# A change to a kernel

A Trainium2 kernel in raw Bass. Each change is traced through the code before it is run; then its result is given, and at the end why.

## The inputs

From the reference program:

~~~python
D_MODEL = 1024
BATCH = 1
SEQ = 256
DEPTH = 2
BLOCK = 128
EPS = 1e-6
NEG = -1e30
MLA_HEADS = 8
MLA_Q_RANK = 256
MLA_KV_RANK = 128
MLA_NOPE = 64
MLA_ROPE = 32
MLA_V = 64
MLA_WIDTH = MLA_HEADS * MLA_V
ROPE_THETA = 10000.0
SWA_HEADS = 8
SWA_KV_HEADS = 2
SWA_GROUP = SWA_HEADS // SWA_KV_HEADS
SWA_HEAD_DIM = 64
SWA_WINDOW = 128
SWA_WIDTH = SWA_HEADS * SWA_HEAD_DIM
SWA_KV_WIDTH = SWA_KV_HEADS * SWA_HEAD_DIM
DIFF_HEADS = 4
DIFF_HEAD_DIM = 64
DIFF_WIDTH = DIFF_HEADS * 2 * DIFF_HEAD_DIM
REL_BUCKETS = 32
REL_MAX_DIST = 128
REL_HEADS = SWA_HEADS + DIFF_HEADS
N_BRANCH = 3
IN_SPLITS = (MLA_Q_RANK, MLA_KV_RANK, MLA_ROPE, MLA_WIDTH,
             SWA_WIDTH, SWA_KV_WIDTH, SWA_KV_WIDTH, SWA_WIDTH,
             DIFF_WIDTH, DIFF_WIDTH, DIFF_WIDTH, DIFF_WIDTH,
             N_BRANCH * D_MODEL)
IN_COLS = sum(IN_SPLITS)
DEPTH_2 = 1
GRID_W = 64
CTX_LEN = 256
NA_HEAD_DIM = 64
N_NA_HEADS = (D_MODEL // 2) // NA_HEAD_DIM
NA_WIN_H = 8
NA_WIN_W = 16
def setup_inputs(seed=0):
    out = dict(first_inputs(seed))
    for name, value in second_inputs(seed + 1).items():
        if name != "x":
            out[name + "_2"] = value
    return out
def setup_inputs(seed=0):
    import zlib
    import numpy as np
    out = dict(_drawn_inputs(seed))
    spreads = {}
    factors = {'g_q': 2.696, 'sink': 8.0, 'g_post2_2': 4.34, 'na_rpb_2': 7.704}
    for name, (base, spread) in spreads.items():
        noise = np.random.default_rng([zlib.crc32(name.encode()), seed]).standard_normal(out[name].shape)
        drawn = base * np.exp(spread * noise) if base else spread * noise
        out[name] = jnp.asarray(drawn.astype(out[name].dtype))
    for name, factor in factors.items():
        out[name] = (out[name] * factor).astype(out[name].dtype)
    return out
~~~

## The kernel

This version passes the check below. Parts that the changes do not touch are left out, as marked.

~~~python
from contextlib import ExitStack
import math
import numpy as np
import concourse.bass as bass
from concourse import mybir
ALU = mybir.AluOpType
ACT = mybir.ActivationFunctionType
F32 = mybir.dt.float32
U32 = mybir.dt.uint32
AX_X = mybir.AxisListType.X
P = 128
D = 1024
S = 256
KT = D // P
TT = S // P
LAYERS = 2
EPS = 1e-6
NEG = -1e30
SPLIT = dict(cq=256, ckv=128, kr=32, za=512, qb=512, kb=128, vb=128, zb=512, qc=512, kc=512, vc=512, zc=512, g=3 * D)
COL, _o = {}, 0
for _k, _n in SPLIT.items():
    COL[_k] = _o
    _o += _n
IN_COLS = _o
MLA_H, NOPE, ROPE, VD = 8, 64, 32, 64
QK = NOPE + ROPE
BAND = 3 * P
REL = 512
SLOT = 4 * 512
RING = 6
MRING = 12
def layer_loads():
    loads = []
    def chunk(name, rows, c0, w):
        for r in range(0, rows, 512):
            loads.append((name, r, min(4, (rows - r) // P), c0, w))
# ... lines 37 to 56 left out
LOADS = layer_loads()
NLOAD = len(LOADS)
# ... lines 59 to 99 left out
JOBS = layer_jobs()
NJOB = len(JOBS)
BANKS = 3
assert NJOB % BANKS == 0, NJOB
FIRST_FILL = next(n for n, j in enumerate(JOBS) if j[0] == "z")
FIRST_WO = next(n for n, j in enumerate(JOBS) if j[0] == "wo")
JOB_OF = {}
for _n, _j in enumerate(JOBS):
    JOB_OF[_j[0], _j[1]] = _n
LAST_USER = {}
# ... lines 110 to 112 left out
UNITS = [("swa", h, 0) for h in range(8)] + [("diff", h, c) for h in range(4) for c in range(2)] + [("mla", h, 0) for h in range(8)]
NU = len(UNITS)
TURN = {}
# ... lines 116 to 118 left out
NTURN = len(TURN)
TICKS = NU + 1
def fill_jobs(t):
    n = FIRST_WO - FIRST_FILL
    return range(FIRST_FILL + t * n // TICKS, FIRST_FILL + (t + 1) * n // TICKS)
def tile_of(u):
    kind, h, _ = UNITS[u]
    if kind == "swa":
        return h // 2, h % 2 == 1
    if kind == "diff":
        return 4 + h, True
    return 8 + h // 2, h % 2 == 1
def pv_after(tile):
    return 2 * (tile + 1) if tile < 4 else 8 + tile - 3 if tile < 8 else 12 + 2 * (tile - 7)
def turns_upto(u):
    return sum(1 for x in TURN if x <= u)
def rotation(n, half):
    r = np.zeros((n, n), np.float32)
    for b in range(0, n, 2 * half):
        for i in range(half):
            r[b + i, b + half + i] = -1.0
            r[b + half + i, b + i] = 1.0
    return r.T.copy()
def bucket(rel):
    n = np.abs(rel)
    nf = np.maximum(n, 1).astype(np.float32)
    large = 8 + (np.log(nf / np.float32(8)) / np.float32(math.log(16.0)) * np.float32(8)).astype(np.int32)
    return np.where(rel > 0, 16, 0) + np.where(n < 8, n, np.minimum(large, 15))
# ... lines 147 to 189 left out
CONST, NCONST = {}, []
# ... lines 191 to 196 left out
def t5_onehot():
    rel = np.arange(REL) - 255
    b = bucket(rel)
    out = np.zeros((33, REL), np.float32)
    out[b, np.arange(REL)] = 1.0
    out[32] = np.where(np.abs(rel) <= 128, 0.0, NEG)
    return out
def na_onehot():
    qc, kc = np.arange(64)[:, None], np.arange(64)[None, :]
    dc = np.clip(kc - qc + 15, 0, 30)
    w0 = np.clip(qc - 8, 0, 48)
    out = np.zeros((32, 64, 64), np.float32)
    inside = (kc >= w0) & (kc < w0 + 16)
    out[np.where(inside, dc, 0), qc, kc] = inside
    out[31] = np.where(inside, 0.0, NEG)
    return out.reshape(32, 4096)
# ... lines 213 to 216 left out
NLV = _o
# ... lines 218 to 221 left out
NVV = _o
class Signal:
    def __init__(self, sem, per=0, base=0):
        self.sem, self.per, self.base, self.l, self.n = sem, per, base, 0, 0
    def enter(self, l):
        self.l, self.n = l, 0
    def at(self, l, k):
        assert not isinstance(l, int) or l * self.per + k + self.base > 0, "a wait that has nothing to wait for"
        assert isinstance(l, int) or k + self.base > 0, "a wait that may be against zero"
        return l * self.per + k + self.base
    def up(self):
        self.n += 1
        return 1
    def last(self):
        return self.at(self.l, self.n)
NA_H, HG_H, CH = 8, 4, 32
NCHUNK = 2 * S // CH
IN2 = {k: 512 * i for i, k in enumerate(("qn", "kn", "vn", "qh", "zf", "zb", "ih", "gh"))}
def second_loads():
    loads = []
    for c in range(12):
        for r in (0, 512):
            loads.append(("w_mod_2", r, 4, 512 * c, 512))
    for c in IN2.values():
        for r in (0, 512):
            loads.append(("w_in_2", r, 4, c, 512))
    for c in range(2):
        for r in (0, 512):
            loads.append(("w_out_2", r, 4, 512 * c, 512))
    return loads
LOADS2 = second_loads()
# ... lines 253 to 282 left out
JOB2 = {(j[0], j[1]): n for n, j in enumerate(JOBS2)}
LAST2 = {i: n for n, j in enumerate(JOBS2) for i in j[2]}
# ... lines 285 to 287 left out
def fill2(t):
    n = AFTER_FILL2 - FILL2
    return range(FILL2 + t * n // TICKS2, FILL2 + (t + 1) * n // TICKS2)
def chunk_at(d, p):
    return p if d == 0 else (7 - p if p < 8 else 23 - p)
NE, CAP, FF = 16, 32, 2752
HALF = FF // 2
PIECE = [(0, 512), (512, 512), (1024, HALF - 1024)]
DT = -(-HALF // P)
GROUP = P // CAP
MLOAD = 24 + 12
def down_tiles(i):
    return [(j, min(P, HALF - j * P)) for j in (2 * i, 2 * i + 1) if j < DT]
def blocks_kernel(nc, A, out):
    scr_t5 = nc.dram_tensor("t5_rows", (12, P, REL), F32, kind="Internal").ap()
    scr_na = nc.dram_tensor("na_rows", (120, 4096), F32, kind="Internal").ap()
    with ExitStack() as ctx:
        arena = ctx.enter_context(nc.sbuf_tensor("arena", [P, 53200], F32))
        psum = ctx.enter_context(nc.psum_tensor("banks", [P, 8, 512], F32))
        def sem(name):
            return ctx.enter_context(nc.semaphore(name))
        mark = [0]
        def take(n, at=None):
            if at is None:
                at = mark[0]
                mark[0] += n
                assert mark[0] <= 53200, mark[0]
            return arena[:, at:at + n]
        ring = take(RING * SLOT).rearrange("p (s n) -> p s n", s=RING)
        q0 = mark[0]
        G = take(24 * S)
        hT = take(8 * S)
# ... lines 320 to 341 left out
        E = take(3 * 512)
# ... lines 343 to 348 left out
        def C(name):
            later, a, b = CONST[name]
            return (cst2 if later else cst)[:, a:b]
        def V(name, i=0, n=None):
            a, b = VV[name]
            return vv[:, a + i:(b if n is None else a + i + n)]
        def L(name, i=0, n=None):
            a, b = LV[name]
            return lv[:, a + i:(b if n is None else a + i + n)]
        def view(t, a, b):
            return t.rearrange("p (a b) -> p a b", a=a, b=b)
        ident, ones = C("ident"), C("ones")
        xv, xnv = view(x, 2, D), view(xn, 2, D)
        Gv, hTv, zv = view(G, 24, S), view(hT, 8, S), view(zs, 12, S)
        MR = G[:, 0:3 * D]
# ... lines 364 to 370 left out
        NAH = arena[:, q0 + 24 * S:q0 + 24 * S + 4096]
        EN = G[:, 0:4096]
        T5 = E[:, 0:REL]
        T5S = E[:, REL:2 * REL]
        TAB = th[:, 0:12 + 120]
        ss, ms, rs = small[:, 0:2], small[:, 2:4], small[:, 4:6]
        AB = small[:, 8:40]
# ... lines 378 to 388 left out
        SB = [psum[:, 3, :], psum[:, 4, :]]
        TB, OB, MB = psum[:, 5, :], psum[:, 6, :], psum[:, 7, :]
        OBv = view(OB, 2, S)
        ring_full = [sem(f"ring_full{i}") for i in range(RING)]
        job_done = Signal(sem("product_done"), NJOB)
# ... lines 394 to 429 left out
        def enter(name, l):
            for s_ in by_engine[name]:
                s_.enter(l)
        def leave(name):
            for s_ in by_engine[name]:
                if s_.per and s_ is not job_done:
                    assert s_.n == s_.per, (s_.sem.name if hasattr(s_.sem, "name") else s_, name, s_.n, s_.per)
        def made(l, j):
            return (l + 1) * NJOB + j + 1
        def reader(j):
            return bank_read[j % BANKS].sem
        def free(l, j):
            return bank_read[j % BANKS].at(l, j // BANKS)
        def taken(l, j):
            return bank_read[j % BANKS].at(l, j // BANKS + 1)
        def dram(name, l, r, k, c0, w):
            return A[name][bass.ds(l, 1), r:r + k * P, c0:c0 + w].rearrange("o (k p) c -> p (o k) c", p=P)
        block = ctx.enter_context(nc.Block())
        @block.sync
        def _(sp):
            sp.sem_inc(job_done.sem, NJOB)
            for s_ in (*bank_read, misc_read, x_done, pt_done):
                sp.sem_inc(s_.sem, s_.base)
            with sp.Fori(0, LAYERS) as l:
                for i, (name, r, k, c0, w) in enumerate(LOADS):
                    if i < RING:
                        sp.wait_ge(job_done.sem, l * NJOB + LAST_USER[i - RING + NLOAD] + 1)
                    else:
                        sp.wait_ge(job_done.sem, (l + 1) * NJOB + LAST_USER[i - RING] + 1)
                    s_ = i % RING
                    sp.dma_start(view(ring[:, s_, 0:k * w], k, w), dram(name, l, r, k, c0, w)).then_inc(ring_full[s_], 16)
# ... lines 461 to 475 left out
                def slot(i):
                    if i not in waited:
                        waited.add(i)
                        pe.wait_ge(ring_full[i % RING], 16 * (l * (NLOAD // RING) + i // RING + 1))
                    _, _, k, _, w = LOADS[i]
                    return view(ring[:, i % RING, 0:k * w], k, w)
                def pair(b, i0, c0, rhs, rows=P):
                    for i in range(2):
                        for kt in range(8):
                            w = slot(i0 + kt // 4)[:, kt % 4, c0 + i * P:c0 + i * P + P]
                            mm = pe.matmul(b[:, i * S:i * S + S], w, rhs[:, kt, :], start=kt == 0, stop=kt == 7)
                    return mm
                def one(outp, i0, cols, rhs):
                    for kt in range(8):
                        mm = pe.matmul(outp, cols(slot(i0 + kt // 4)[:, kt % 4, :]), rhs[:, kt, :], start=kt == 0, stop=kt == 7)
                    return mm
# ... lines 492 to 596 left out
                def turn(u):
                    n = TURN[u]
                    pe.wait_ge(pn_done.sem, pn_done.at(l, u + 1))
                    pe.wait_ge(pt_done.sem, pt_done.at(l, n))
                    for kt in range(2):
                        for t in range(2):
                            mm = pe.transpose(TB[:, kt * S + t * P:kt * S + t * P + P],
                                              Ev[:, u % 3, t * S + kt * P:t * S + kt * P + P], ident)
                    mm.then_inc(t_done.sem, t_done.up())
                def values(u):
                    kind, h, _ = UNITS[u]
                    n, (m, _) = TURN[u], tile_of(u)
                    pe.wait_ge(pt_done.sem, pt_done.at(l, n + 1))
                    if m >= 2:
                        pe.wait_ge(o_read.sem, o_read.at(l, m - 1))
                    rows = slice(0, P) if kind == "diff" else slice(64 * (h % 2), 64 * (h % 2) + 64)
                    for kt in range(2):
                        v_ = (vbv[:, kt, 64 * (h // 4):64 * (h // 4) + 64] if kind == "swa" else
                              vcv[:, kt, h * P:h * P + P] if kind == "diff" else vmv[:, kt, h * 64:h * 64 + 64])
                        mm = pe.matmul(OBv[rows, m % 2, :], v_, pTv[:, n % 2, kt * S:kt * S + S], start=kt == 0, stop=kt == 1)
                    mm.then_inc(pv_done.sem, pv_done.up())
# ... lines 618 to 698 left out
                def copy_job(j, outp, inp, func=ACT.Copy, **kw):
                    act.wait_ge(job_done.sem, made(l, j))
                    nc.scalar.activation(outp, inp, func, **kw).then_inc(reader(j), 1)
# ... lines 702 to 744 left out
                def softmax_exp(u):
                    kind, h, c = UNITS[u]
                    act.wait_ge(mx_ready.sem, mx_ready.at(l, u + 1))
                    for t in range(2):
                        src = SB[u % 2][:, t * S:t * S + S] if kind == "mla" else Ev[:, u % 3, t * S:t * S + S]
                        ins = nc.scalar.activation(Ev[:, u % 3, t * S:t * S + S], src, ACT.Exp, bias=nmx[:, u % 3, t:t + 1],
                                                   scale=QK ** -0.5 if kind == "mla" else 1.0,
                                                   accum_out=den[:, u % 3, t:t + 1])
                    if kind == "swa":
                        ins = nc.scalar.activation(esink[:, u % 3, :], nmx[:, u % 3, :], ACT.Exp,
                                                   bias=L("sink", h, 1), scale=1.0)
                    ins.then_inc(exp_done.sem, exp_done.up())
# ... lines 757 to 796 left out
        def _(pool):
            pool.wait_ge(const_in, 32)
            minus_half = C("half")
            with pool.Fori(0, LAYERS) as l:
                enter("pool", l)
                def root(k, outp, inp):
                    pool.wait_ge(ms_ready.sem, ms_ready.at(l, k))
                    nc.gpsimd.tensor_tensor(outp, inp, minus_half[:, 0:inp.shape[1]], ALU.pow).then_inc(rs_ready.sem, rs_ready.up())
                root(1, rs, ms)
                root(2, rs4, ms4)
                for h in range(4):
                    if h >= 1:
                        pool.wait_ge(misc_done.sem, misc_done.at(l, 4 + 2 * (h - 1)))
                    root(3 + h, drs, dms)
                root(7, rs, ms)
                leave("pool")
        @block.vector
        def _(dve):
# ... lines 815 to 834 left out
            with dve.Fori(0, LAYERS) as l:
# ... lines 836 to 897 left out
                R = slice(NOPE, QK)
# ... lines 899 to 975 left out
                for t in range(TICKS):
# ... lines 977 to 979 left out
                    if t >= 11 and (t - 11) % 2 == 0 and (t - 11) // 2 < 4:
                        h = (t - 11) // 2
                        dve.wait_ge(misc_done.sem, misc_done.at(l, 3 + 2 * h))
                        if h >= 1:
                            dve.wait_ge(rs_ready.sem, rs_ready.at(l, 2 + h))
                        nc.vector.tensor_scalar(dms, MB[:, 0:2], EPS, None, ALU.add).then_inc(ms_ready.sem, ms_ready.up())
                    if t >= 12 and (t - 12) % 2 == 0 and (t - 12) // 2 < 4:
                        h = (t - 12) // 2
                        dve.wait_ge(misc_done.sem, misc_done.at(l, 4 + 2 * h))
                        nc.vector.tensor_tensor(zv[:, 4 + h, :], zv[:, 4 + h, :], MB[:, 0:S], ALU.mult).then_inc(misc_read.sem, misc_read.up())
                    for j in fill_jobs(t):
                        kind, n, _ = JOBS[j]
# ... lines 992 to 1009 left out
                for n in range(12):
                    j = JOB_OF["wo", n]
                    br, i2 = divmod(n, 4)
                    dve.wait_ge(job_done.sem, made(l, j))
                    if n == 0:
                        for i in range(12):
# ... lines 1016 to 1018 left out
                    if br == 0:
                        nc.vector.scalar_tensor_tensor(hT[:, a], gsl, 1.0, bank[j % BANKS], ALU.add, ALU.mult).then_inc(reader(j), 1)
                    else:
                        nc.vector.scalar_tensor_tensor(th[:, 0:512], gsl, 1.0, bank[j % BANKS], ALU.add, ALU.mult).then_inc(v_own.sem, v_own.up())
                        dve.wait_ge(v_own.sem, v_own.last())
                        dve.wait_ge(reader(JOB_OF["wo", n - 4]), taken(l, JOB_OF["wo", n - 4]))
                        nc.vector.tensor_tensor(hT[:, a], hT[:, a], th[:, 0:512], ALU.add).then_inc(reader(j), 1)
                        dve.wait_ge(reader(j), taken(l, j))
                for n in range(4):
                    j = JOB_OF["wout", n]
                    c, t = divmod(n, 2)
                    dve.wait_ge(job_done.sem, made(l, j))
                    nc.vector.tensor_copy(xnv[:, t, 512 * c:512 * c + 512], bank[j % BANKS]).then_inc(reader(j), 1)
                dve.wait_ge(ss_ready.sem, ss_ready.at(l, 3))
# ... lines 1033 to 1045 left out
        def at(a, n):
            return arena[:, a:a + n]
# ... lines 1048 to 1053 left out
        GH = qcT
        m2 = [b2]
        def take2(n):
            a = m2[0]
            m2[0] += n
            return at(a, n)
        G2 = take2(D)
        mix = take2(8 * S)
        vna = take2(2048)
        nab = take2(4096)
        EZ = take2(4096)
        qh = take2(1024)
        assert m2[0] <= b2 + 14848 - 162
        KK = [at(q0, 2048), at(q0 + 2048, 2048)]
        QD = [at(q0 + 4096, 1024), at(q0 + 5120, 1024)]
        KC = at(q0 + 6144, 4096)
        Kb, CS = KC[:, 0:2048], KC[:, 2048:4096]
        Vbd = [KC[:, 0:2048], KC[:, 2048:4096]]
        KD = [nab[:, 0:1024], nab[:, 1024:2048]]
        SX = [nab[:, 2048:3072], nab[:, 3072:4096]]
        KTb = vna[:, 0:1024]
        ST = vna[:, 1024:1536]
        AT = EZ[:, 0:2048]
        HG = EZ[:, 2048:3072]
        qT2v, qR2v, kzrv, kzcv = view(qT2, 4, S), view(qR2, 4, S), view(kzr, 8, S), view(kzc, 8, S)
        hcTv, cxv, mixv = view(hcT, 8, S), view(cx, 2, D), view(mix, 8, S)
        vnav, Vnv, GHv = view(vna, 4, 512), view(Vn, 4, 512), view(GH, 2, 512)
        nabv = nab.rearrange("p (t h k) -> p t h k", t=2, h=8)
        EZv = EZ.rearrange("p (d h t) -> p d h t", d=2, h=4)
        qhv = view(qh, 4, S)
        KKv, QDv, KDv = [view(a, 4, 512) for a in KK], [view(a, 4, S) for a in QD], [view(a, 4, S) for a in KD]
        Vbdv = [a.rearrange("p (t c v) -> p t c v", t=4, c=4) for a in Vbd]
        SXv = [view(a, 8, P) for a in SX]
        STv = ST.rearrange("p (d i v) -> p d i v", d=2, i=2)
        HGv = view(HG, 2, 512)
        rawk = E[:, 0:1024]
        OT = [TB, OB]
        sm2 = take(160, at=b2 + 14848 - 162)
        ss4 = s4
        mc2 = sm2[:, 0:64].rearrange("p (a b) -> p a b", a=32)
        AB1 = [sm2[:, 64:80], sm2[:, 80:96]]
        AB2 = sm2[:, 96:112]
        lb = sm2[:, 112:132]
        msn, rsn = sm2[:, 132:140], sm2[:, 140:148]
        nm2, dn2, rd2 = sm2[:, 148:151], sm2[:, 151:154], sm2[:, 154:157]
# ... lines 1099 to 1115 left out
        xd2 = Signal(sem("x_updated_2"))
        L2 = LAYERS
        def bank2(j):
            return bank[j % BANKS]
        @block.sync
        def _(sp):
            for i, (name, r, k, c0, w) in enumerate(LOADS2):
                if i < RING:
                    sp.wait_ge(job_done.sem, L2 * NJOB + LAST_USER[i - RING + NLOAD] + 1)
                else:
                    sp.wait_ge(job_done.sem, (L2 + 1) * NJOB + LAST2[i - RING] + 1)
                s_ = i % RING
                src = A[name][0, r:r + k * P, c0:c0 + w].rearrange("(k p) c -> p k c", p=P)
                sp.dma_start(view(ring[:, s_, 0:k * w], k, w), src).then_inc(ring_full[s_], 16)
        @block.tensor
        def _(pe):
            waited = set()
            def slot(i):
                if i not in waited:
                    waited.add(i)
                    pe.wait_ge(ring_full[i % RING], 16 * (L2 * (NLOAD // RING) + i // RING + 1))
                _, _, k, _, w = LOADS2[i]
                return view(ring[:, i % RING, 0:k * w], k, w)
            def job(j):
# ... lines 1140 to 1157 left out
                elif kind in ("cT", "xT2", "xT3"):
                    pe.wait_ge(xn2.sem, xn2.at(0, {"cT": 2, "xT2": 2, "xT3": 3}[kind]))
                    src = cxv if kind == "cT" else xnv
                    for i in range(2):
# ... lines 1162 to 1281 left out
        def _(act):
            act.wait_ge(x_done.sem, x_done.at(LAYERS, 0))
            act.dma_start(cst2, A["consts2"]).then_inc(cst2_in, 16)
            for j in range(12):
                act.wait_ge(job_done.sem, made(L2, j))
                nc.scalar.copy(MR2[:, 512 * j:512 * j + 512], bank2(j)).then_inc(reader(j), 1)
                if j == 0:
# ... lines 1289 to 1306 left out
            def out_job(j, outp, inp, func=ACT.Copy, **kw):
                act.wait_ge(job_done.sem, made(L2, j))
                nc.scalar.activation(outp, inp, func, **kw).then_inc(reader(j), 1)
            def modulated(kind, i, dst, ab):
                j = JOB2[kind, i]
                b = bank2(j)
                act.wait_ge(job_done.sem, made(L2, j))
                nc.scalar.activation(dst[:, 2 * i, :], b[:, 0:S], ACT.Identity, bias=ab[:, 2 * i:2 * i + 1],
                                     scale=ab[:, 8 + 2 * i:9 + 2 * i])
                nc.scalar.activation(dst[:, 2 * i + 1, :], b[:, S:2 * S], ACT.Identity, bias=ab[:, 2 * i + 1:2 * i + 2],
                                     scale=ab[:, 9 + 2 * i:10 + 2 * i]).then_inc(reader(j), 1)
# ... lines 1318 to 1331 left out
            for t in range(TICKS2):
                if t < UNITS2:
                    act.wait_ge(mx2.sem, mx2.at(0, t + 1))
                    nc.scalar.activation(Ev[:, t % 3, :], Ev[:, t % 3, :], ACT.Exp, bias=nm2[:, t % 3:t % 3 + 1],
                                         accum_out=dn2[:, t % 3:t % 3 + 1]).then_inc(ex2.sem, ex2.up())
                if t >= 1:
                    u = t - 1
# ... lines 1339 to 1342 left out
                for j in fill2(t):
# ... lines 1344 to 1347 left out
                    elif kind in ("zf", "zb"):
                        dst = EZv[:, int(kind == "zb"), 2 * (n % 2):2 * (n % 2) + 2, S * (n // 2):S * (n // 2) + S]
                        act.wait_ge(job_done.sem, made(L2, j))
                        nc.scalar.activation(dst, view(b, 2, S), ACT.Exp, scale=-1.0).then_inc(reader(j), 1)
                    elif kind == "ih":
# ... lines 1353 to 1364 left out
            for w in range(8):
                h, d = divmod(w, 2)
                j = JOB2["kkT", w]
                act.wait_ge(job_done.sem, made(L2, j))
                if h >= 1:
                    act.wait_ge(job_done.sem, made(L2, JOB2["kv", 8 * (h - 1) + 6 + d]))
                nc.scalar.copy(KTb[:, 512 * d:512 * d + 512], bank2(j)).then_inc(reader(j), 1)
            act.wait_ge(in2.sem, in2.at(0, 8))
            for t in range(2):
                nc.scalar.activation(th[:, 512 * t:512 * t + 512], OT[t], ACT.Square).then_inc(sq2.sem, sq2.up())
            for n in range(2):
                j = JOB2["oT", n]
                out_job(j, mix[:, 1024 + 512 * n:1024 + 512 * n + 512], bank2(j))
            for n in range(4):
                j = JOB2["wo2", n]
                c, t = divmod(n, 2)
                act.wait_ge(reader(j), taken(L2, j))
                if n == 3:
                    act.wait_ge(oa2.sem, oa2.last())
                ins = nc.scalar.activation(E[:, 512 * (n % 3):512 * (n % 3) + 512], xnv[:, t, 512 * c:512 * c + 512],
                                           ACT.Square, accum_out=s4[:, 2 * t + c:2 * t + c + 1])
                ins.then_inc((oa2 if n < 3 else sq2).sem, (oa2 if n < 3 else sq2).up())
            act.wait_ge(xd2.sem, xd2.at(0, 1))
            for t in range(2):
                ins = nc.scalar.activation(hT[:, D * t:D * t + D], xv[:, t, :], ACT.Square, accum_out=ss4[:, t:t + 1])
            ins.then_inc(sq2.sem, sq2.up())
            for i in (0, 2):
                modulated("xT3", i, hTv, AB2)
        @block.gpsimd
        def _(pool):
            pool.wait_ge(x_done.sem, x_done.at(LAYERS, 0))
            for t in range(2):
                for rq in range(2):
                    for h in range(NA_H):
                        src = bass.AP(tensor=scr_na.tensor, offset=(h * 15 + 7 - 2 * t - rq) * 4096,
                                      ap=[[64, 64], [4096, 4], [1, 64]])
                        pool.dma_start(nabv[64 * rq:64 * rq + 64, t, h, :].rearrange("p (a b) -> p a b", a=4), src).then_inc(nab_in, 16)
            half = C("half")
            pool.wait_ge(ms2.sem, ms2.at(0, 1))
            nc.gpsimd.tensor_tensor(rsn[:, 0:4], msn[:, 0:4], half[:, 0:4], ALU.pow).then_inc(rs2.sem, rs2.up())
            pool.wait_ge(qk2.sem, qk2.at(0, 2))
            nc.gpsimd.memset(KC, 0.0).then_inc(vz.sem, vz.up())
            pool.wait_ge(vz.sem, vz.last())
            for h in range(HG_H):
                if h >= 2:
                    pool.wait_ge(job_done.sem, (L2 + 1) * NJOB + JOB2["kv", 8 * (h - 2) + 7] + 1)
                for c in range(4):
                    r = slice(32 * c, 32 * c + 32)
                    ins = nc.gpsimd.tensor_copy(Vbdv[h % 2][r, :, c, :], Vnv[r, :, h * P:h * P + P])
                ins.then_inc(vb0.sem, vb0.up())
            pool.wait_ge(ms2.sem, ms2.at(0, 2))
            nc.gpsimd.tensor_tensor(rsn[:, 0:4], msn[:, 0:4], half[:, 0:4], ALU.pow).then_inc(rs2.sem, rs2.up())
            pool.wait_ge(ms2.sem, ms2.at(0, 3))
            nc.gpsimd.tensor_tensor(rsn[:, 4:8], msn[:, 4:8], half[:, 0:4], ALU.pow).then_inc(rs2.sem, rs2.up())
            for k in (4, 5):
                pool.wait_ge(ms2.sem, ms2.at(0, k))
                nc.gpsimd.tensor_tensor(rsn[:, 0:2], msn[:, 0:2], half[:, 0:2], ALU.pow).then_inc(rs2.sem, rs2.up())
        @block.vector
        def _(dve):
            l0, l1 = V("lbl", 0, 4), V("lbl", 4, 4)
            nc.vector.tensor_tensor(lb[:, 16:20], l0, l1, ALU.max).then_inc(own2.sem, own2.up())
            dve.wait_ge(own2.sem, own2.last())
            nc.vector.tensor_tensor(lb[:, 0:4], l0, lb[:, 16:20], ALU.subtract)
            nc.vector.tensor_tensor(lb[:, 4:8], l1, lb[:, 16:20], ALU.subtract).then_inc(lbs.sem, lbs.up())
            dve.wait_ge(sq2.sem, sq2.at(0, 2))
            nc.vector.tensor_scalar(msn[:, 0:4], ss4, 1.0 / D, EPS, ALU.mult, ALU.add).then_inc(ms2.sem, ms2.up())
            dve.wait_ge(rs2.sem, rs2.at(0, 1))
            nc.vector.tensor_scalar(xnv[:, 0, :], xv[:, 0, :], rsn[:, 0:1], None, ALU.mult).then_inc(xn2.sem, xn2.up())
            nc.vector.tensor_scalar(xnv[:, 1, :], xv[:, 1, :], rsn[:, 1:2], None, ALU.mult)
            nc.vector.tensor_scalar(cxv[:, 0, :], cxv[:, 0, :], rsn[:, 2:3], None, ALU.mult)
# ... lines 1435 to 1444 left out
            for i in range(8):
                j = JOB2["modT2", i]
                dve.wait_ge(job_done.sem, made(L2, j))
                part = bank2(j).rearrange("p (a k c) -> p a c k", a=4, k=4)[:, :, 0:2, :]
                nc.vector.tensor_reduce(mc2[:, 4 * i:4 * i + 4, :], part, AX_X, ALU.add).then_inc(reader(j), 1)
            for i in range(5, 8):
                dve.wait_ge(reader(JOB2["modT2", i]), taken(L2, JOB2["modT2", i]))
            for k, ab in enumerate((AB1[0], AB1[1])):
# ... lines 1453 to 1457 left out
                dve.wait_ge(own2.sem, own2.last())
            nc.vector.tensor_tensor(AB2[:, 0:8], mc2[:, 16:24, 0], V("bsh2"), ALU.add).then_inc(own2.sem, own2.up())
            dve.wait_ge(own2.sem, own2.last())
            nc.vector.tensor_tensor(AB2[:, 8:16], mc2[:, 24:32, 0], V("bsc2"), ALU.add).then_inc(own2.sem, own2.up())
            dve.wait_ge(own2.sem, own2.last())
            nc.vector.scalar_tensor_tensor(AB2[:, 8:16], AB2[:, 8:16], 1.0, V("gpre2"), ALU.add, ALU.mult).then_inc(cols2.sem, cols2.up())
            dve.wait_ge(row_in, 64)
            for n in range(4):
                j = JOB2["gate2", n]
                g_, r_ = ((G1, E[:, 0:D]), (G2, th))[n // 2]
                a = slice(512 * (n % 2), 512 * (n % 2) + 512)
                dve.wait_ge(job_done.sem, made(L2, j))
                nc.vector.tensor_tensor(r_[:, a], bank2(j), r_[:, a], ALU.add).then_inc(own2.sem, own2.up())
                dve.wait_ge(own2.sem, own2.last())
# ... lines 1472 to 1476 left out
            for kind, dst, ab in (("cT", hcTv, AB1[1]), ("xT2", hTv, AB1[0])):
                for i in (1, 3):
                    j = JOB2[kind, i]
                    b = bank2(j)
                    dve.wait_ge(job_done.sem, made(L2, j))
                    for k in range(2):
                        kt = 2 * i + k
# ... lines 1484 to 1486 left out
            for n in range(2):
                j = JOB2["tkc", n]
                b = view(bank2(j), 2, S)
                dve.wait_ge(job_done.sem, made(L2, j))
                nc.vector.tensor_copy(kzcv[0:64, 4 * n:4 * n + 4:2, :], b[0:64])
                nc.vector.tensor_copy(kzcv[64:P, 4 * n + 1:4 * n + 4:2, :], b[64:P]).then_inc(reader(j), 1)
            two = lambda a: a.unsqueeze(1).to_broadcast([P, 2, S])
            for kind in ("rq", "rk"):
                for n in range(2):
                    j = JOB2[kind, n]
                    dve.wait_ge(job_done.sem, made(L2, j))
                    tmp = view(th[:, 0:512], 2, S)
                    nc.vector.tensor_tensor(tmp, view(bank2(j), 2, S), two(C("sinna")), ALU.mult).then_inc(own2.sem, own2.up())
# ... lines 1500 to 1581 left out
            for k in range(4):
                j = JOB2["A", k]
                dve.wait_ge(job_done.sem, made(L2, j))
                mask = C("low" if k < 2 else "high").unsqueeze(1).to_broadcast([P, 4, P])
                nc.vector.tensor_tensor(view(AT[:, 512 * k:512 * k + 512], 4, P), view(bank2(j), 4, P), mask, ALU.mult).then_inc(reader(j), 1)
            for h in range(HG_H):
                for s_ in range(4):
                    js = [JOB2["kv", 8 * h + 2 * s_ + d] for d in range(2)]
                    for j in js:
                        dve.wait_ge(job_done.sem, made(L2, j))
                    last = 3 if s_ < 3 else 2
                    for cc in range(last + 1):
# ... lines 1594 to 1628 left out
            for n in range(4):
                j = JOB2["wo2", n]
                c, t = divmod(n, 2)
                dve.wait_ge(job_done.sem, made(L2, j))
                nc.vector.tensor_copy(xnv[:, t, 512 * c:512 * c + 512], bank2(j)).then_inc(reader(j), 1)
            dve.wait_ge(sq2.sem, sq2.at(0, 5))
# ... lines 1635 to 1637 left out
            nc.vector.tensor_scalar(msn[:, 0:2], ss, 1.0 / D, EPS, ALU.mult, ALU.add).then_inc(ms2.sem, ms2.up())
            dve.wait_ge(rs2.sem, rs2.at(0, 4))
            for t in range(2):
                nc.vector.scalar_tensor_tensor(xnv[:, t, :], xnv[:, t, :], rsn[:, t:t + 1], G1, ALU.mult, ALU.mult).then_inc(own2.sem, own2.up())
                dve.wait_ge(own2.sem, own2.last())
                ins = nc.vector.tensor_tensor(xv[:, t, :], xv[:, t, :], xnv[:, t, :], ALU.add)
            ins.then_inc(xd2.sem, xd2.up())
            dve.wait_ge(sq2.sem, sq2.at(0, 6))
            nc.vector.tensor_scalar(msn[:, 0:2], ss4[:, 0:2], 1.0 / D, EPS, ALU.mult, ALU.add).then_inc(ms2.sem, ms2.up())
            dve.wait_ge(rs2.sem, rs2.at(0, 5))
            nc.vector.tensor_scalar(xnv[:, 0, :], xv[:, 0, :], rsn[:, 0:1], None, ALU.mult)
            nc.vector.tensor_scalar(xnv[:, 1, :], xv[:, 1, :], rsn[:, 1:2], None, ALU.mult).then_inc(xn2.sem, xn2.up())
            for i in (1, 3):
                j = JOB2["xT3", i]
                b = bank2(j)
                dve.wait_ge(job_done.sem, made(L2, j))
                for k in range(2):
                    kt = 2 * i + k
                    ins = nc.vector.tensor_scalar(hTv[:, kt, :], b[:, k * S:k * S + S], AB2[:, 8 + kt:9 + kt],
                                                  AB2[:, kt:kt + 1], ALU.mult, ALU.add)
                ins.then_inc(reader(j), 1)
        mring = arena[:, 0:MRING * SLOT].rearrange("p (s n) -> p s n", s=MRING)
        m3 = [b2 + D]
        def take3(n):
            a = m3[0]
            m3[0] += n
            assert m3[0] <= b2 + 14848 - 162
            return at(a, n)
        OH = view(take3(2 * NE * CAP), 2, NE * CAP)
        SPR = view(take3(2 * NE * CAP), 2, NE * CAP)
        aff = view(take3(2 * NE), 2, NE)
        affT, affW = take3(S), take3(S)
        vals, idxf = take3(CAP), take3(CAP)
        idxu = take3(CAP).bitcast(U32)
        REP = view(take3(2 * P), 2, P)
        own_slot = view(take3(2 * NE), 2, NE)
        wr = view(take3(8 * NE), 8, NE)
        xsT = view(take3(8 * P), 8, P)
        GT = view(take3(2 * S), 2, S)
# ... lines 1677 to 1679 left out
        Y = take3(D)
        zero = take3(P)
        acc = [SB[0], SB[1], TB, OB]
        moe_full = [sem(f"expert_slot_full{i}") for i in range(MRING)]
        wr_in = sem("router_weights_in")
        routed = Signal(sem("router_product"))
# ... lines 1686 to 1690 left out
        xs_ready, hid_ready, gt_ready, yv_ready = (Signal(sem(n), k, b) for n, k, b in (
            ("gathered_ready", 2, 0), ("hidden_ready", 12, 0), ("scatter_ready", 4, 0), ("y_copied_vector", 4, 1)))
        tha_ready, ht_ready, ya_ready = (Signal(sem(n), k, b) for n, k, b in (
            ("expert_tanh", 12, 0), ("hidden_copied", 12, 1), ("y_copied_scalar", 4, 1)))
        own3 = Signal(sem("vector_step_3"), 12)
        fin_a, fin_v, fin_p = Signal(sem("final_scalar")), Signal(sem("final_vector")), Signal(sem("final_root"))
        out_done = sem("output_written")
        @block.sync
        def _(sp):
            sp.sem_inc(dn_done.sem, 6)
            for s_ in (ht_ready, ya_ready, yv_ready):
                sp.sem_inc(s_.sem, s_.base)
            with sp.Fori(0, NE // GROUP) as q:
                for e4 in range(GROUP):
                    for i in range(MLOAD):
                        if i < 12:
                            sp.wait_ge(dn_done.sem, q * dn_done.per + 6 * e4 + i // 2 + 1)
                            if e4 == 0 and i < RING:
                                last = max(m for m in range(len(LOADS2)) if m % RING == i)
                                sp.wait_ge(job_done.sem, (L2 + 1) * NJOB + LAST2[last] + 1)
                            elif e4 == 0:
                                sp.wait_ge(routed.sem, 1)
                        else:
                            sp.wait_ge(gu_done.sem, q * gu_done.per + 3 * e4 + (i - 12) // 8 + 1)
                        s_ = i % MRING
                        if i < 24:
                            pc, kh, g = i // 8, i // 4 % 2, i % 4
                            c0, w = PIECE[pc]
                            src = A["w_gate_2" if g < 2 else "w_up_2"][0, bass.ds(q * GROUP + e4, 1), 512 * kh:512 * kh + 512,
                                                                       (g % 2) * HALF + c0:(g % 2) * HALF + c0 + w]
                            sp.dma_start(view(mring[:, s_, 0:4 * w], 4, w),
                                         src.rearrange("o (k p) c -> p (o k) c", p=P)).then_inc(moe_full[s_], 16)
                        else:
                            hf, i2 = divmod(i - 24, 6)
                            tiles = down_tiles(i2)
                            rows = tiles[0][1]
                            r0 = hf * HALF + tiles[0][0] * P
                            src = A["w_down_2"][0, bass.ds(q * GROUP + e4, 1), r0:r0 + sum(x_[1] for x_ in tiles), :]
                            sp.dma_start(view(mring[0:rows, s_, 0:len(tiles) * D], len(tiles), D),
                                         src.rearrange("o (k p) c -> p (o k) c", p=rows)).then_inc(moe_full[s_], 16)
            for t in range(2):
                sp.wait_ge(fin_v.sem, fin_v.at(0, 2 * t + 4))
                sp.dma_start(out[0, t * P:t * P + P, :], xv[:, t, :]).then_inc(out_done, 16)
            sp.wait_ge(out_done, 32)
        @block.tensor
        def _(pe):
            pe.wait_ge(wr_in, 16)
            for i in range(4):
                pe.wait_ge(reader(JOB2["xT3", i]), taken(L2, JOB2["xT3", i]))
            for t in range(2):
                for kt in range(8):
                    mm = pe.matmul(MB[:, t * NE:t * NE + NE], hTv[:, kt, t * P:t * P + P], wr[:, kt, :], start=kt == 0, stop=kt == 7)
            mm.then_inc(routed.sem, routed.up())
            pe.wait_ge(zeroed3.sem, zeroed3.at(0, 1))
            for a_ in acc:
                pe.matmul(a_, zero, G2[:, 0:512], start=True, stop=True)
            pe.wait_ge(rv.sem, rv.at(0, 3))
            for t in range(2):
                mm = pe.transpose(MB[0:NE, t * P:t * P + P], aff[:, t, :], ident)
            mm.then_inc(routed.sem, routed.up())
            pe.wait_ge(rv.sem, rv.at(0, 5))
            pe.matmul(MB, ones[0:NE, :], SPR[0:NE, 0, :], start=True, stop=True).then_inc(routed.sem, routed.up())
            pe.wait_ge(rv.sem, rv.at(0, 6))
            for k in range(2):
                mm = pe.matmul(MB[:, NE * k:NE * k + NE], REP[0:NE, k, :], ident[0:NE, 0:NE], start=True, stop=True)
            mm.then_inc(routed.sem, routed.up())
            pe.wait_ge(rv.sem, rv.at(0, 7))
            with pe.Fori(0, NE // GROUP) as q:
                for s_ in (gx_done, gu_done, tt_done, dn_done, sc_done):
                    s_.enter(q)
                for i in range(2):
                    copied = ya_ready if i == 0 else yv_ready
                    pe.wait_ge(copied.sem, copied.at(q, 0))
                    for k in range(4):
                        for t in range(2):
                            kt = 4 * i + k
                            mm = pe.matmul(bank[i][:, k * P:k * P + P], xnv[:, t, kt * P:kt * P + P],
                                           OH[:, t, bass.ds(q * P, P)], start=t == 0, stop=t == 1)
                    mm.then_inc(gx_done.sem, gx_done.up())
                def slot(e4, i, rows=P, n=4, w=512):
                    pe.wait_ge(moe_full[i % MRING], 16 * (q * (GROUP * 3) + 3 * e4 + i // MRING + 1))
                    return view(mring[0:rows, i % MRING, 0:n * w], n, w)
                def scatter(e4):
                    pe.wait_ge(ya_ready.sem, ya_ready.at(q, e4 + 1))
                    pe.wait_ge(yv_ready.sem, yv_ready.at(q, e4 + 1))
                    pe.wait_ge(gt_ready.sem, gt_ready.at(q, e4 + 1))
                    for t in range(2):
                        for c in range(2):
                            mm = pe.matmul(acc[2 * t + c], GT[:, e4 % 2, t * P:t * P + P], Y[:, 512 * c:512 * c + 512],
                                           start=False, stop=False, skip_group_check=True)
                    mm.then_inc(sc_done.sem, sc_done.up())
                def turn(e4, pc):
                    n = 3 * e4 + pc
                    pe.wait_ge(hid_ready.sem, hid_ready.at(q, n + 1))
                    pe.wait_ge(ht_ready.sem, ht_ready.at(q, n))
                    c0, w = PIECE[pc]
                    for b in range(0, w, P):
                        r = min(P, w - b)
                        mm = pe.transpose(MB[0:r, b:b + P], hid[:, c0 + b:c0 + b + r], ident)
                    mm.then_inc(tt_done.sem, tt_done.up())
# ... lines 1791 to 1833 left out
        def _(act):
            act.dma_start(wr, A["w_router_2"][0].rearrange("(k p) e -> p k e", p=P)).then_inc(wr_in, 16)
            act.wait_ge(rv.sem, rv.at(0, 1))
            for t in range(2):
                ins = nc.scalar.activation(aff[:, t, :], MB[:, NE * t:NE * t + NE], ACT.Exp, bias=rsn[:, t:t + 1],
                                           accum_out=rsn[:, 2 + t:3 + t])
            ins.then_inc(ra.sem, ra.up())
            with act.Fori(0, NE // GROUP) as q:
                for s_ in (tha_ready, ht_ready, ya_ready):
                    s_.enter(q)
                def tanh(e4, pc):
                    c0, w = PIECE[pc]
                    act.wait_ge(gu_done.sem, gu_done.at(q, 3 * e4 + pc + 1))
                    nc.scalar.activation(thm[0:64, c0:c0 + w], bank[pc][0:64, 0:w], ACT.Tanh, scale=0.5).then_inc(tha_ready.sem, tha_ready.up())
                def copy(e4, pc):
                    n = 3 * e4 + pc
                    _, w = PIECE[pc]
                    full, rest = divmod(w, P)
                    act.wait_ge(tt_done.sem, tt_done.at(q, n + 1))
                    d_ = 4 * pc
                    ins = nc.scalar.copy(hTv3[:, d_:d_ + full, :], view(MB, 4, P)[:, 0:full, 0:64])
                    if rest:
                        ins = nc.scalar.copy(hTv3[0:rest, d_ + full, :], MB[0:rest, P * full:P * full + 64])
                    ins.then_inc(ht_ready.sem, ht_ready.up())
                for e4 in range(GROUP):
                    tanh(e4, 0)
                    tanh(e4, 1)
                    copy(e4, 0)
                    tanh(e4, 2)
                    copy(e4, 1)
                    copy(e4, 2)
                    act.wait_ge(dn_done.sem, dn_done.at(q, 6 * e4 + 6 + 6))
                    nc.scalar.copy(Y[:, 0:512], bank[0]).then_inc(ya_ready.sem, ya_ready.up())
            act.wait_ge(sc_done.sem, sc_done.at(NE // GROUP, 0))
            for t in range(2):
                for c in range(2):
                    n = 2 * t + c
                    nc.scalar.activation(hidT[:, 0:512] if n == 0 else (thm, sg, hid)[n - 1][:, 0:512], acc[n],
                                         ACT.Square, accum_out=s4[:, n:n + 1]).then_inc(fin_a.sem, fin_a.up())
        @block.gpsimd
        def _(pool):
            pool.wait_ge(xd2.sem, xd2.at(0, 1))
            nc.gpsimd.memset(hid, 0.0)
            nc.gpsimd.memset(zero, 0.0).then_inc(zeroed3.sem, zeroed3.up())
            pool.wait_ge(fin_v.sem, fin_v.at(0, 2))
            nc.gpsimd.tensor_tensor(rsn[:, 0:2], msn[:, 0:2], C("half")[:, 0:2], ALU.pow).then_inc(fin_p.sem, fin_p.up())
        @block.vector
        def _(dve):
            dve.wait_ge(routed.sem, routed.at(0, 1))
            nc.vector.tensor_reduce(rsn[:, 0:2], view(MB[:, 0:2 * NE], 2, NE), AX_X, ALU.max).then_inc(own2.sem, own2.up())
            dve.wait_ge(own2.sem, own2.last())
            nc.vector.tensor_scalar(rsn[:, 0:2], rsn[:, 0:2], -1.0, None, ALU.mult).then_inc(rv.sem, rv.up())
# ... lines 1886 to 1888 left out
            for t in range(2):
                nc.vector.tensor_scalar(aff[:, t, :], aff[:, t, :], rsn[:, 4 + t:5 + t], None, ALU.mult).then_inc(rv.sem, rv.up())
            dve.wait_ge(routed.sem, routed.at(0, 2))
            cur, nxt = affT[0:NE, :], affW[0:NE, :]
            nc.vector.tensor_copy(cur, MB[0:NE, 0:S]).then_inc(own2.sem, own2.up())
# ... lines 1894 to 1957 left out
    def cols(a):
        return a.reshape(-1, P).T
    def rows(a):
        return np.broadcast_to(a.reshape(1, -1), (P, a.size))
# ... lines 1962 to 1987 left out
def kernel(**inputs):
    import concourse.bacc as _bacc
    from concourse.bass_utils import run_bass_kernel_spmd as _run
    nc = _bacc.Bacc("TRN2", target_bir_lowering=False, num_devices=1)
    arrays, access = {}, {}
    for name, a in lay_out(inputs).items():
        arrays[f"in_{name}_dram"] = a
        access[name] = nc.dram_tensor(f"in_{name}_dram", a.shape, mybir.dt.from_np(a.dtype), kind="ExternalInput").ap()
    out = nc.dram_tensor("out_0_dram", (1, S, D), F32, kind="ExternalOutput").ap()
    blocks_kernel(nc, access, out)
    r = _run(nc, [arrays], core_ids=[0])
    return r.results[0]["out_0_dram"]
~~~

## The check

Each version is built for the chip and then run in the instruction-level simulator with its race detector on. The run must end, and the outputs must be finite and agree with the reference within bounds. A version can fail by a data race, a semaphore race, a deadlock, NaN or inf, wrong values, a read of memory that it has not written, or a refusal by the build. The simulator fills memory that was never written with NaN and refuses most reads of bytes that still belong to an earlier tile.

## Change 1, to the kernel above

~~~diff
--- before.py
+++ after.py
@@ -1071,12 +1071,14 @@
         Vbd = [KC[:, 0:2048], KC[:, 2048:4096]]
         KD = [nab[:, 0:1024], nab[:, 1024:2048]]
         SX = [nab[:, 2048:3072], nab[:, 3072:4096]]
+        hT3 = mix
         KTb = vna[:, 0:1024]
         ST = vna[:, 1024:1536]
         AT = EZ[:, 0:2048]
         HG = EZ[:, 2048:3072]
         qT2v, qR2v, kzrv, kzcv = view(qT2, 4, S), view(qR2, 4, S), view(kzr, 8, S), view(kzc, 8, S)
         hcTv, cxv, mixv = view(hcT, 8, S), view(cx, 2, D), view(mix, 8, S)
+        hT3v = view(hT3, 8, S)
         vnav, Vnv, GHv = view(vna, 4, 512), view(Vn, 4, 512), view(GH, 2, 512)
         nabv = nab.rearrange("p (t h k) -> p t h k", t=2, h=8)
         EZv = EZ.rearrange("p (d h t) -> p d h t", d=2, h=4)
@@ -1386,10 +1388,10 @@
                 ins.then_inc((oa2 if n < 3 else sq2).sem, (oa2 if n < 3 else sq2).up())
             act.wait_ge(xd2.sem, xd2.at(0, 1))
             for t in range(2):
-                ins = nc.scalar.activation(hT[:, D * t:D * t + D], xv[:, t, :], ACT.Square, accum_out=ss4[:, t:t + 1])
+                ins = nc.scalar.activation(hT3[:, D * t:D * t + D], xv[:, t, :], ACT.Square, accum_out=ss4[:, t:t + 1])
             ins.then_inc(sq2.sem, sq2.up())
             for i in (0, 2):
-                modulated("xT3", i, hTv, AB2)
+                modulated("xT3", i, hT3v, AB2)
         @block.gpsimd
         def _(pool):
             pool.wait_ge(x_done.sem, x_done.at(LAYERS, 0))
@@ -1653,7 +1655,7 @@
                 dve.wait_ge(job_done.sem, made(L2, j))
                 for k in range(2):
                     kt = 2 * i + k
-                    ins = nc.vector.tensor_scalar(hTv[:, kt, :], b[:, k * S:k * S + S], AB2[:, 8 + kt:9 + kt],
+                    ins = nc.vector.tensor_scalar(hT3v[:, kt, :], b[:, k * S:k * S + S], AB2[:, 8 + kt:9 + kt],
                                                   AB2[:, kt:kt + 1], ALU.mult, ALU.add)
                 ins.then_inc(reader(j), 1)
         mring = arena[:, 0:MRING * SLOT].rearrange("p (s n) -> p s n", s=MRING)
@@ -1706,13 +1708,13 @@
                         if i < 12:
                             sp.wait_ge(dn_done.sem, q * dn_done.per + 6 * e4 + i // 2 + 1)
                             if e4 == 0 and i < RING:
-                                last = max(m for m in range(len(LOADS2)) if m % RING == i)
-                                sp.wait_ge(job_done.sem, (L2 + 1) * NJOB + LAST2[last] + 1)
+                                sp.wait_ge(in2.sem, in2.at(0, 2 * HG_H))
                             elif e4 == 0:
-                                sp.wait_ge(routed.sem, 1)
+                                last = max(m for m in range(len(LOADS2)) if m % RING == i - RING)
+                                sp.wait_ge(job_done.sem, made(L2, LAST2[last]))
                         else:
                             sp.wait_ge(gu_done.sem, q * gu_done.per + 3 * e4 + (i - 12) // 8 + 1)
-                        s_ = i % MRING
+                        s_ = (i + RING) % MRING
                         if i < 24:
                             pc, kh, g = i // 8, i // 4 % 2, i % 4
                             c0, w = PIECE[pc]
@@ -1739,7 +1741,7 @@
                 pe.wait_ge(reader(JOB2["xT3", i]), taken(L2, JOB2["xT3", i]))
             for t in range(2):
                 for kt in range(8):
-                    mm = pe.matmul(MB[:, t * NE:t * NE + NE], hTv[:, kt, t * P:t * P + P], wr[:, kt, :], start=kt == 0, stop=kt == 7)
+                    mm = pe.matmul(MB[:, t * NE:t * NE + NE], hT3v[:, kt, t * P:t * P + P], wr[:, kt, :], start=kt == 0, stop=kt == 7)
             mm.then_inc(routed.sem, routed.up())
             pe.wait_ge(zeroed3.sem, zeroed3.at(0, 1))
             for a_ in acc:
@@ -1768,8 +1770,9 @@
                                            OH[:, t, bass.ds(q * P, P)], start=t == 0, stop=t == 1)
                     mm.then_inc(gx_done.sem, gx_done.up())
                 def slot(e4, i, rows=P, n=4, w=512):
-                    pe.wait_ge(moe_full[i % MRING], 16 * (q * (GROUP * 3) + 3 * e4 + i // MRING + 1))
-                    return view(mring[0:rows, i % MRING, 0:n * w], n, w)
+                    s_ = (i + RING) % MRING
+                    pe.wait_ge(moe_full[s_], 16 * (q * (GROUP * 3) + 3 * e4 + i // MRING + 1))
+                    return view(mring[0:rows, s_, 0:n * w], n, w)
                 def scatter(e4):
                     pe.wait_ge(ya_ready.sem, ya_ready.at(q, e4 + 1))
                     pe.wait_ge(yv_ready.sem, yv_ready.at(q, e4 + 1))
~~~

### Trace

**Step 1: the hunks.**
- Hunk 1 adds `hT3 = mix` and `hT3v = view(hT3, 8, S)`. No space is taken, since `mix` is `take2(8 * S)`, 2048 columns.
- Hunk 2 moves two ScalarE `Square` outputs and the ScalarE half of `xT3` from `hT` to `hT3`.
- Hunk 3 moves the VectorE half of `xT3`.
- Hunk 4 rotates the expert ring with `s_ = (i + RING) % MRING`. For `e4 == 0`, loads 0 to 5 of an expert now wait for `in2` at 8, and loads 6 to 11 wait for the last `LOADS2` users of slots 0 to 5.
- Hunk 5 makes the router matmul read `hT3v`.
- Hunk 6 rotates `slot` on TensorE.

**Step 2: addresses.** `ring` takes 6 * 2048 columns, 0 to 12288, so `q0` is 12288. `G` is 12288 to 18432 and `hT` is 18432 to 20480. `mring` is columns 0 to 24576. Slots 6, 7 and 8 cover `G`, slot 9 is exactly `hT`, and slots 10 and 11 cover 20480 to 24576. `KK` is 12288 to 16384, `QD` is 16384 to 18432 and `KC` is 18432 to 22528. `mix` is `b2 + 1024` to `b2 + 3072`.

**Step 3: are the old readers of `mix` finished when the squares write it?** ScalarE writes `hT3` after `act.wait_ge(xd2.sem, xd2.at(0, 1))`. VectorE raises `xd2` only after `dve.wait_ge(job_done.sem, made(L2, j))` for all four `wo2` jobs, which are the output products. `job_done` is raised by TensorE in its order, and matmuls complete in program order. ScalarE's own `oT` copies into `mix` come earlier on its queue and feed those products. The chain closes the write-after-read.

**Step 4: squares against the `xT3` results.** With t = 0 the square fills columns 0 to 1023 of `hT3`, with t = 1 columns 1024 to 2047. The second increments `sq2`. VectorE waits `sq2.at(0, 6)`, forms `msn`, waits for the root, writes `xnv` and raises `xn2`. TensorE waits `xn2.at(0, 3)` for `xT3`, and both writers wait for `job_done` of their job. ScalarE writes kt 0, 1, 4, 5; VectorE writes 2, 3, 6, 7. The eight blocks are disjoint and all follow both squares. Every operand is fp32 SBUF or a PSUM input, legal for both engines.

**Step 5: does phase three overwrite `hT3` too early?** `m3` starts at `b2 + D`. `OH` takes 2 * 16 * 32 = 1024 columns and `SPR` another 1024, so together they are exactly `mix`. That is a new overlap of live data. The later take3 buffers, `wr` and `zero` included, start at `b2 + 3072` or above. The scalar queue's `wr` DMA therefore misses `hT3`, and so does Pool's memset of `zero`. The vector block begins with `dve.wait_ge(routed.sem, routed.at(0, 1))`, and that increment is on the last router matmul. VectorE writes of `OH` or `SPR` thus follow the last read of `hT3v`. The printed ScalarE and Pool code writes neither. TensorE reads `hT3v` after waiting for all four `xT3` readers. No stale `hTv` remains in a printed line of this stage.

**Step 6: the rotation.** For e4 = 0: i = 0 gives slot 6, i = 5 slot 11, i = 6 slot 0, i = 11 slot 5, i = 12 slot 6, i = 24 slot 6, i = 35 slot 5. MLOAD = 36 is a multiple of 12, so the next expert's i = 0 again gets slot 6. Two loads share a slot exactly when they did before, and the `dn_done` and `gu_done` waits depend on i alone. Load 24 replaces load 12 and waits for `3 * e4 + 2`, the piece holding loads 8 to 15. Load 12 replaces load 0 and waits for piece 0.

TensorE uses the same formula. For q = 0, e4 = 0, i = 0 it waits `moe_full[6]` at 16; for i = 12 at 32; for i = 35 `moe_full[5]` at 48. For q = 3, e4 = 3, i = 35 the wait is 16 * (36 + 9 + 2 + 1) = 768, which equals 48 loads of 16. Each slot has its own semaphore, and each reload waits for TensorE's use of the preceding load. Increments therefore do not mix.

**Step 7: slots 0 to 5 at the hand-over.** `LOADS2` has 24 + 16 + 4 = 44 entries. For i = 6, residue 0, `last` is 42; i = 7 gives 43; i = 8 to 11 give 38 to 41. `made(L2, LAST2[last])` equals `(L2 + 1) * NJOB + LAST2[last] + 1`, the old threshold. Load i = 6 lands in slot 0, whose last occupant was load 42. That pairing is right.

**Step 8: can the early waits hang?** `in2.at(0, 2 * HG_H)` is `in2.at(0, 8)`, the value ScalarE already waits for. TensorE's path to it needs no expert load, and all 44 `LOADS2` DMAs precede it on the SP queue. Repeating the wait for q = 1 to 3 with a satisfied threshold is harmless.

**Step 9: what in columns 12288 to 24576 is live after `in2` reaches 8?** ScalarE squares `OT[t]` after that count, so the head products into `TB` and `OB` are complete. Products using `KK`, `QD` and `KC` belong to those heads, and in-order TensorE completion covers their reads. Pool's last `Vbd` writes feed the same products. VectorE's work on `CS` feeds products through the state; its lines are partly unseen. The `hT` uses after this point were the squares, `xT3` and the router, all moved to `mix`. `HG` is in `EZ`; `AT`, `KD`, `SX`, `KTb` and `ST` are also in the `b2` region.

**Step 10: is anything else in slots 10 and 11?** `KC` explains columns up to 22528. Columns 22528 to 24576 are given out in lines 320 to 341, which are left out. `GH = qcT` is the doubtful name: the gate is plausibly read by VectorE when `HG` is formed, after `in2` at 8. `th`, `E`, `G1`, `x` and `xn` are also used after it. `x`, `xn` and `E` cannot be placed from printed lines, though `x` and `xn` are live through the whole expert loop and so must be outside `mring`. The place of `qcT` is not shown. If it lay between 22528 and 24576, load 5 into slot 11 would race with the gate's read; no printed line puts it there.

**Step 11: weighing.** The new `mix` overlap is closed by `routed.at(0, 1)` and the `xd2` chain, and the rotation is the same on both sides. The riskiest new access is the load into slots 6 to 11 after `in2` at 8. TensorE completion order closes it for `KK`, `QD` and `KC`, while the address of `GH` remains unshown. No fault follows from the printed lines, so a pass is expected, with a data race as the main alternative.

Verdict before the run: it passes the check (chance of passing: 70 in 100).

### Result

The version passed the check.

## Why change 1 passed

A near version failed with a data race:

~~~text
RaceCondition: Single-core race (core 0)
WRITE(arena) without proper synchronization with prior op WRITE(arena) that updates expert_slot_full9 to 16, but this WRITE only waited on expert_slot_full9 >= 0. The prior op is SDMA packets on HWDGE queue of SP (qSPDynamicHW) engines 0,1,2,3,4,5,6,7,8,9,10,11,12,13,14,15 (#155 on engine 0).
[cut]
~~~

From that version to this one:

~~~diff
--- before.py
+++ after.py
@@ -1072,4 +1072,5 @@
         KD = [nab[:, 0:1024], nab[:, 1024:2048]]
         SX = [nab[:, 2048:3072], nab[:, 3072:4096]]
+        hT3 = mix
         KTb = vna[:, 0:1024]
         ST = vna[:, 1024:1536]
@@ -1078,4 +1079,5 @@
         qT2v, qR2v, kzrv, kzcv = view(qT2, 4, S), view(qR2, 4, S), view(kzr, 8, S), view(kzc, 8, S)
         hcTv, cxv, mixv = view(hcT, 8, S), view(cx, 2, D), view(mix, 8, S)
+        hT3v = view(hT3, 8, S)
         vnav, Vnv, GHv = view(vna, 4, 512), view(Vn, 4, 512), view(GH, 2, 512)
         nabv = nab.rearrange("p (t h k) -> p t h k", t=2, h=8)
@@ -1387,8 +1389,8 @@
             act.wait_ge(xd2.sem, xd2.at(0, 1))
             for t in range(2):
-                ins = nc.scalar.activation(hT[:, D * t:D * t + D], xv[:, t, :], ACT.Square, accum_out=ss4[:, t:t + 1])
+                ins = nc.scalar.activation(hT3[:, D * t:D * t + D], xv[:, t, :], ACT.Square, accum_out=ss4[:, t:t + 1])
             ins.then_inc(sq2.sem, sq2.up())
             for i in (0, 2):
-                modulated("xT3", i, hTv, AB2)
+                modulated("xT3", i, hT3v, AB2)
         @block.gpsimd
         def _(pool):
@@ -1654,5 +1656,5 @@
                 for k in range(2):
                     kt = 2 * i + k
-                    ins = nc.vector.tensor_scalar(hTv[:, kt, :], b[:, k * S:k * S + S], AB2[:, 8 + kt:9 + kt],
+                    ins = nc.vector.tensor_scalar(hT3v[:, kt, :], b[:, k * S:k * S + S], AB2[:, 8 + kt:9 + kt],
                                                   AB2[:, kt:kt + 1], ALU.mult, ALU.add)
                 ins.then_inc(reader(j), 1)
@@ -1707,5 +1709,5 @@
                             sp.wait_ge(dn_done.sem, q * dn_done.per + 6 * e4 + i // 2 + 1)
                             if e4 == 0 and i < RING:
-                                sp.wait_ge(job_done.sem, made(L2, JOB2["oT", 0]))
+                                sp.wait_ge(in2.sem, in2.at(0, 2 * HG_H))
                             elif e4 == 0:
                                 last = max(m for m in range(len(LOADS2)) if m % RING == i - RING)
@@ -1740,5 +1742,5 @@
             for t in range(2):
                 for kt in range(8):
-                    mm = pe.matmul(MB[:, t * NE:t * NE + NE], hTv[:, kt, t * P:t * P + P], wr[:, kt, :], start=kt == 0, stop=kt == 7)
+                    mm = pe.matmul(MB[:, t * NE:t * NE + NE], hT3v[:, kt, t * P:t * P + P], wr[:, kt, :], start=kt == 0, stop=kt == 7)
             mm.then_inc(routed.sem, routed.up())
             pe.wait_ge(zeroed3.sem, zeroed3.at(0, 1))
~~~

Load `i` = 3 goes to slot (3 + 6) % 12 = 9, columns 18432 to 20480, which is exactly `hT`. The starting kernel held that slot back with `sp.wait_ge(routed.sem, 1)`, after the router's last read of `hT`. The early fill drops that wait.

The near version filled after `made(L2, JOB2["oT", 0])` but still wrote its squares and `xT3` results to `hT`. ScalarE waits there for `xd2` and `job_done`, never for `expert_slot_full9`. The message says this: a write to `arena` with `expert_slot_full9 >= 0` against the SP DMA that raises it to 16. The later write is likely the `Square` into `hT[:, D * t:D * t + D]`; no instruction is named.

The deciding line is `hT3 = mix`, with both writers and the router matmul moved to it. `mix` lies at `b2 + 1024` to `b2 + 3072`, outside the expert ring. `OH` and `SPR` reuse it, but VectorE starts that stage at `routed.at(0, 1)`, after the last read of `hT3v`.

The fill now waits for `in2` at 8, the count ScalarE takes before reading `OT`. The deciding rule comes from the code and the message: a DMA destination may not overlap a buffer whose accesses nothing orders with it.

On a chip. No chip run of this version is shown, and a pass in the simulator leaves that open.

The trace in hindsight. The forecast was right. Steps 2, 5 and 9 decided it: slot 9 equals `hT`, all later uses moved to `mix`, and `routed` guards its reuse.

Step 6 is false in "the `dn_done` and `gu_done` waits depend on i alone": the counts also use q and e4, as in `q * dn_done.per + 6 * e4 + i // 2 + 1`. They do not depend on the slot, so the finding stands.

Step 9 rested on left-out lines: the increment of `in2` and the work on `CS` are not printed. Step 10 left open `GH` and columns 22528 to 24576. The clean run shows no race there in the simulator; the addresses remain unprinted.

To carry over. When a ring's prefill is moved earlier, map each slot's columns to every buffer aliased there, and check that each use after the new wait has moved out or is ordered with the DMA. Then check who reuses the new home.
